# A change to a kernel

A Trainium2 kernel in raw Bass. Each change is traced through the code before it is run; then its result is given, and at the end why.

## The inputs

From the reference program:

~~~python
D_MODEL = 1024
BATCH = 1
SEQ = 2048
DEPTH = 1
DEC_BATCH = 8
DEC_SEQ = 8
PAST_LEN = 4096
PAGE_SIZE = 128
HEAD_DIM = 64
N_GROUPS = 3
WINDOWS = (128, 512, 2048)
DILATIONS = (1, 4, 16)
N_BACK = 128
HEADS_PER_GROUP = D_MODEL // 128
A_HEADS = N_GROUPS * HEADS_PER_GROUP
A_QKV = A_HEADS * HEAD_DIM
A_OUT = HEADS_PER_GROUP * HEAD_DIM
ATTN_BLOCK = 128
ATTN_SCALE = HEAD_DIM ** -0.5
B_HEADS = D_MODEL // 256
B_F_HEAD = 128
B_I_HEAD = D_MODEL // (2 * B_HEADS)
B_F = B_HEADS * B_F_HEAD
B_I = B_HEADS * B_I_HEAD
B_OUT = B_I
CHUNK = 64
IN_COLS = 3 * A_QKV + A_OUT + 2 * B_F + B_I + B_OUT + 2 * D_MODEL
EPS = 1e-6
kernel_name = 'hybrid_dilated_attn_hgrn2_decode_step'
_drawn_inputs = setup_inputs
def setup_inputs(seed: int = 0) -> dict:
    key = jax.random.key(seed)
    ks = jax.random.split(key, 20)
    def nrm(k, shape, s):
        return jax.random.normal(k, shape, jnp.float32) * s
    kv_shape = lambda g: (DEPTH, DEC_BATCH, min(WINDOWS[g], PAST_LEN), 2, HEADS_PER_GROUP, HEAD_DIM)
    return {
        'x_prompt': nrm(ks[0], (BATCH, SEQ, D_MODEL), 1.0),
        'x_sample': nrm(ks[1], (DEC_BATCH, DEC_SEQ, D_MODEL), 1.0),
        'cache_kv_g0': nrm(ks[2], kv_shape(0), 1.0),
        'cache_kv_g1': nrm(ks[3], kv_shape(1), 1.0),
        'cache_kv_g2': nrm(ks[4], kv_shape(2), 1.0),
        'state_hgrn': nrm(ks[5], (DEPTH, DEC_BATCH, B_HEADS, B_F_HEAD, B_I_HEAD), 0.3),
        'c_prompt': nrm(ks[6], (BATCH, D_MODEL), 1.0),
        'c_sample': nrm(ks[7], (DEC_BATCH, D_MODEL), 1.0),
        'norm_gain': 1.0 + nrm(ks[8], (DEPTH, D_MODEL), 0.1),
        'w_ada': nrm(ks[9], (DEPTH, D_MODEL, 3 * D_MODEL), 0.5 * D_MODEL ** -0.5),
        'b_ada': nrm(ks[10], (DEPTH, 3 * D_MODEL), 0.01),
        'w_in': nrm(ks[11], (DEPTH, D_MODEL, IN_COLS), D_MODEL ** -0.5),
        'q_norm_gain': 1.0 + nrm(ks[12], (DEPTH, HEAD_DIM), 0.1),
        'k_norm_gain': 1.0 + nrm(ks[13], (DEPTH, HEAD_DIM), 0.1),
        'hgrn_lb_logits': nrm(ks[14], (DEPTH + 1, B_F), 0.5),
        'hgrn_out_norm_gain': 1.0 + nrm(ks[15], (DEPTH, B_I_HEAD), 0.1),
        'w_branch_a': nrm(ks[16], (DEPTH, A_OUT, D_MODEL), A_OUT ** -0.5),
        'w_branch_b': nrm(ks[17], (DEPTH, B_OUT, D_MODEL), B_OUT ** -0.5),
        'w_out': nrm(ks[18], (DEPTH, D_MODEL, D_MODEL), D_MODEL ** -0.5),
    }
def setup_inputs(seed=0):
    import zlib
    import numpy as np
    out = dict(_drawn_inputs(seed))
    spreads = {}
    factors = {'cache_kv_g0': 8.0,
     'cache_kv_g1': 4.667,
     'cache_kv_g2': 25.456,
     'q_norm_gain': 8.0,
     'hgrn_out_norm_gain': 5.418}
    for name, (base, spread) in spreads.items():
        noise = np.random.default_rng([zlib.crc32(name.encode()), seed]).standard_normal(out[name].shape)
        drawn = base * np.exp(spread * noise) if base else spread * noise
        out[name] = __import__('jax').numpy.asarray(drawn.astype(out[name].dtype))
    for name, factor in factors.items():
        out[name] = (out[name] * factor).astype(out[name].dtype)
    return out
~~~

## The kernel

This version passes the check below. Parts that the changes do not touch are left out, as marked.

~~~python
from contextlib import ExitStack
import concourse.bass as bass
from concourse import mybir
ALU = mybir.AluOpType
ACT = mybir.ActivationFunctionType
F32 = mybir.dt.float32
F32R = mybir.dt.float32r
U32 = mybir.dt.uint32
AX = mybir.AxisListType
P = 128
D = 1024
KD = D // P
SEQ = 2048
SB, ST = 8, 8
NS = SB * ST
NT = SEQ + NS
G = 3
DIL = (1, 4, 16)
PAIRS = 4
HD = 64
BLK = SEQ // P
# ... lines 22 to 24 left out
CH = 512
NCH = SEQ // CH
ORow = 132
# ... lines 28 to 32 left out
        return r + 4 * P * b, 4, b > 0
    return i, 16, False
def first_signals(pool, sems):
    for sem in sems:
        pool.sem_inc(sem, 1)
def phase_input(nc, t, dr):
    DVE_KD = 5
    with ExitStack() as ctx:
        sb = lambda name, *a: ctx.enter_context(nc.sbuf_tensor("input_" + name, *a))
# ... lines 42 to 48 stand in the diff
        c_rec = sb("c_rec", [P, KD, 9], F32)
        c_act = sb("c_act", [P, KD, 9], F32)
        b_sb = sb("b_sb", [P, 24], F32)
        gain_sb = sb("gain_sb", [P, KD], F32)
        ones_d = sb("ones_d", [P, P], F32)
        w_ada = [sb(f"w_ada{i}", [P, KD, CH], F32) for i in range(2)]
        x_sb = [sb(f"x_sb{i}", [P, KD, CH], F32) for i in range(2)]
        x_sq = sb("x_sq", [P, KD, CH], F32)
        log_ms = sb("log_ms", [P, CH], F32)
        rstd = sb("rstd", [P, CH], F32)
        ada_ps, gate_ps = ps("ada_ps", [P, 56, 9], F32), ps("gate_ps", [P, 56, 9], F32)
        ss_ps = ps("ss_ps", [P, CH], F32)
        small = sem("small_loaded")
        w_in = [sem(f"w_ada_loaded{i}") for i in range(2)]
# ... lines 63 to 67 left out
        hT, mod, gate = t["hT"], t["mod"], t["gate"]
        xs = dr["xT"]
        with nc.Block() as block:
            @block.gpsimd
            def _(pool):
                first_signals(pool, sems)
            @block.sync
            def _(sp):
# ... lines 76 to 84 left out
                def load_w(c):
                    if c >= 2:
                        sp.wait_ge(ada_done, 1 + c - 1)
                    sp.dma_start(w_ada[c % 2][:, :, :], dr["w_ada"][c]).then_inc(w_in[c % 2], 16)
# ... lines 89 to 93 left out
            def _(pe):
                def sums(c):
# ... lines 96 to 101 left out
                def vectors(c):
                    pe.wait_ge(w_in[c % 2], 1 + 16 * (c // 2 + 1))
# ... lines 104 to 114 left out
            def _(act):
                act.preload_act_table_set("natural_log_exp_and_others")
                act.wait_ge(small, 1 + 64)
                act.activation(c_exp[:, :, :], c_sb[:, :, :], ACT.Exp, scale=-1.0).then_inc(c_done, 1)
# ... lines 119 to 122 left out
                def leave(nth, xn, n):
                    act.wait_ge(ss_done, 1 + nth)
                    act.wait_ge(xn_done, 1 + xn)
                    act.activation(log_ms[:, 0:n], ss_ps[:, 0:n], ACT.Ln, bias=t["eps"][:, 0:1]).then_inc(ms_done, 1)
                    act.wait_ge(ms_done, 1 + nth)
                    act.activation(rstd[:, 0:n], log_ms[:, 0:n], ACT.Exp, scale=-0.5).then_inc(r_done, 1)
# ... lines 129 to 138 left out
            def _(dve):
                dve.wait_ge(c_done, 1 + 1)
                dve.tensor_scalar(c_rec[:, :, :], c_exp[:, :, :], 1.0, None, ALU.add).then_inc(steps, 1)
                dve.wait_ge(steps, 1 + 1)
                dve.reciprocal(c_exp[:, :, :], c_rec[:, :, :]).then_inc(steps, 1)
                dve.wait_ge(steps, 1 + 2)
                dve.tensor_tensor(c_act[:, :, :], c_exp[:, :, :], c_sb[:, :, :], ALU.mult).then_inc(silu_done, 1)
                def normed(c):
                    n = CH if c < NCH else NS
                    dve.wait_ge(r_done, 1 + c + 1)
                    dve.tensor_tensor(hT[:, :, c * CH:c * CH + n], x_sb[c % 2][:, :, 0:n],
                                      rstd[:, 0:n].unsqueeze(1).broadcast_to([P, KD, n]), ALU.mult).then_inc(xn_done, 1)
# ... lines 151 to 153 left out
                dve.tensor_tensor(mod[:, :, :], ada_ps[:, 0:16, :], b_sb[:, 0:16].unsqueeze(2).broadcast_to([P, 16, 9]),
                                  ALU.add).then_inc(steps, 1)
                dve.wait_ge(steps, 1 + 3)
                dve.tensor_scalar(mod[:, 8:16, :], mod[:, 8:16, :], 1.0, None, ALU.add).then_inc(steps, 1)
                dve.wait_ge(steps, 1 + 4)
                dve.tensor_tensor(mod[:, 8:16, :], mod[:, 8:16, :], gain_sb[:, :].unsqueeze(2).broadcast_to([P, 8, 9]),
                                  ALU.mult).then_inc(mod_done, 1)
# ... lines 161 to 163 left out
                for k in range(DVE_KD):
                    dve.tensor_scalar(hT[:, k, 0:SEQ], hT[:, k, 0:SEQ], mod[:, 8 + k, 0:1], mod[:, k, 0:1],
                                      ALU.mult, ALU.add).then_inc(h_done, 1)
                per_token = lambda a: a.unsqueeze(3).broadcast_to([P, KD, SB, ST])
                split = lambda a: a.rearrange("p k (b t) -> p k b t", t=ST)
                dve.tensor_tensor(split(x_sb[0][:, :, 0:NS]), split(hT[:, :, SEQ:NT]), per_token(mod[:, 8:16, 1:9]),
                                  ALU.mult).then_inc(steps, 1)
                dve.wait_ge(steps, 1 + 5)
                dve.tensor_tensor(split(hT[:, :, SEQ:NT]), split(x_sb[0][:, :, 0:NS]), per_token(mod[:, 0:8, 1:9]),
                                  ALU.add).then_inc(h_done, 1)
# ... lines 174 to 179 stand in the diff
        sb = lambda name, *a: ctx.enter_context(nc.sbuf_tensor("attention_" + name, *a))
        ps = lambda name, *a: ctx.enter_context(nc.psum_tensor("attention_" + name, *a))
        sems = []
        def sem(name):
            sems.append(ctx.enter_context(nc.semaphore("attention_" + name)))
            return sems[-1]
        hT = t["hT"]
        w_sb = [sb(f"w_{x}", [P, KD, P], F32) for x in "qkv"]
        qk = [[sb(f"{x}T{g}", [P, NT], F32) for g in range(G)] for x in "qk"]
        v_sb = [sb(f"v{g}", [P, BLK + 1, 2, HD + 1], F32) for g in range(G)]
        dist = [sb(f"dist{g}", [P, 2, 2 * P], F32) for g in range(G)]
# ... lines 191 to 196 left out
        o_out = sb("o_out", [P, BLK, ORow], F32)
        gains = sb("gains", [P, 2], F32)
        ident, ones_h = t["ident"], sb("ones_h", [P, P], F32)
        u_ps = [ps(f"u_ps{i}", [P, CH], F32) for i in range(3)]
        ss_ps = ps("ss_ps", [P, CH], F32)
        s_ps = [ps(f"s_ps{h}", [P, 2 * P], F32) for h in range(2)]
        t_ps = ps("t_ps", [P, 4, P], F32)
        o_ps = ps("o_ps", [P, 2, HD + 1], F32)
        const_in = sem("const_loaded")
        w_in = [sem(f"w_{x}_loaded") for x in "qkv"]
        dist_in = sem("dist_loaded")
        ones_set, gain_set = sem("ones_set"), sem("gain_set")
        unit_done, sq_done, ss_done, ms_done, r_done, evac_done = (sem(n) for n in
            ("unit_done", "sq_done", "ss_done", "ms_done", "r_done", "evac_done"))
# ... lines 211 to 213 left out
        half_out = [sem(f"o_half{i}_stored") for i in range(2)]
        kv_out = sem("kv_stored")
        KV = 16 * 5
        def project_unit(pe, g, n, i):
# ... lines 218 to 222 left out
            if j == 0:
                pe.wait_ge(w_in[kind], 1 + n * 16 + 16)
# ... lines 225 to 229 left out
            elif j < NCH:
                for b in range(4):
                    lo, step, _ = block_tokens(g, 4 * j + b)
# ... lines 233 to 238 left out
            mm.then_inc(unit_done, 1)
# ... lines 240 to 246 left out
        def square_unit(act, n, i):
# ... lines 248 to 250 left out
            act.wait_ge(unit_done, 1 + n * UNITS + (i + 1))
            act.wait_ge(ss_done, 1 + n * 10 + i)
            act.activation(sq[:, 0:w], u_ps[i % 3][:, 0:w], ACT.Square).then_inc(sq_done, 1)
        def root(act, n, i):
# ... lines 255 to 261 left out
            act.activation(rstd[:, 0:w], log_ms[:, 0:w], ACT.Exp, scale=-0.5).then_inc(r_done, 1)
        def leave_unit(dve, g, n, i):
            kind, j = divmod(i, 5)
            u = u_ps[i % 3]
            if i == 0:
                dve.wait_ge(kv_out, 1 + (n - 1) * KV if not isinstance(n, int) or n > 1 else 0)
# ... lines 268 to 280 left out
        def key_range(g, i):
            lo, step, before = block_tokens(g, i)
            first = 0 if before else 1
            return lo - (0 if first else P * step), step, first
        def score(pe, g, a, i):
# ... lines 286 to 288 left out
            lo, step, _ = block_tokens(g, i)
            klo, _, first = key_range(g, i)
# ... lines 291 to 295 left out
        def turn(pe, g, a, i):
            pe.wait_ge(exp_done, 1 + a * 32 + (2 * i + 2))
            pe.wait_ge(copy_done, 1 + a * 16 + i)
            first = key_range(g, i)[2]
# ... lines 300 to 303 left out
        def weigh(pe, g, a, i):
            pe.wait_ge(copy_done, 1 + a * 16 + (i + 1))
            pe.wait_ge(o_done, 1 + a * 16 + i)
            first = key_range(g, i)[2]
# ... lines 308 to 312 left out
        def largest(dve, g, a, i):
# ... lines 314 to 318 left out
            first = key_range(g, i)[2]
# ... lines 320 to 325 left out
        def weights(act, g, a, i):
            act.wait_ge(t_done, 1 + a * 16 + i)
            first = key_range(g, i)[2]
# ... lines 329 to 332 left out
        def copy_turned(act, g, a, i):
            act.wait_ge(t_done, 1 + a * 16 + (i + 1))
            act.wait_ge(pv_done, 1 + a * 16 + i)
            first = key_range(g, i)[2]
# ... lines 337 to 400 left out
        def sp_stage(sp, g, jp, a, ng, njp, n, last):
            mg, mjp = ((ng + 1), njp) if n is not None and ng < 2 else (0, jp if n is None else njp + 1)
            load = n is not None and not last
# ... lines 404 to 420 left out
        def stages(eng, stage):
            stage(eng, None, None, None, 0, 0, 0, False)
            def pair(jp, last):
                for g in range(G):
                    ng, njp = ((g + 1), jp) if g < 2 else (0, jp + 1)
                    n = jp * 3 + (g + 1)
                    if last and g == 2:
                        ng = njp = n = None
                    stage(eng, g, jp, jp * 3 + g, ng, njp, n, last and g == 1)
# ... lines 430 to 432 left out
        with nc.Block() as block:
            @block.sync
            def _(sp):
                sp.wait_ge(ones_set, 1 + G)
                sp.dma_start(gains[:, :], dr["qk_gain"]).then_inc(const_in, 16)
                sp.dma_start(ones_h[:, :], dr["ones_h"]).then_inc(const_in, 16)
                load_distances(sp, 0, 0)
                for kind in range(3):
                    load_weights(sp, 0, 0, kind)
                stages(sp, sp_stage)
                sp.wait_ge(kv_out, 1 + 12 * KV)
                sp.wait_ge(half_out[0], 1 + 12 * 32)
                sp.wait_ge(half_out[1], 1 + 12 * 32)
            @block.gpsimd
            def _(pool):
                first_signals(pool, sems)
                for g in range(G):
                    pool.memset(v_sb[g][:, :, :, HD:HD + 1], 1.0).then_inc(ones_set, 1)
            @block.tensor
            def _(pe):
                pe.wait_ge(const_in, 1 + 32)
                pe.wait_ge(ones_set, 1 + G)
                stages(pe, lambda e, g, jp, a, ng, njp, n, last: pe_stage(e, g, a, ng, n))
            @block.scalar
            def _(act):
                act.preload_act_table_set("natural_log_exp_and_others")
                stages(act, lambda e, g, jp, a, ng, njp, n, last: act_stage(e, g, a, ng, n))
            @block.vector
            def _(dve):
                dve.wait_ge(const_in, 1 + 32)
                dve.tensor_scalar(gains[:, 0:1], gains[:, 0:1], -(HD ** -0.5), None, ALU.mult).then_inc(gain_set, 1)
                dve.wait_ge(gain_set, 1 + 1)
                stages(dve, lambda e, g, jp, a, ng, njp, n, last: dve_stage(e, g, a, ng, n))
def phase_sample(nc, t, dr):
    COLS = 3 * CH + P + 3 * ST
    GROUP_OF_BANK = (1, 2, 2, 0)
    QJ = G * HD + 2 * ST
    with ExitStack() as ctx:
        sb = lambda name, *a: ctx.enter_context(nc.sbuf_tensor("sample_" + name, *a))
        ps = lambda name, *a: ctx.enter_context(nc.psum_tensor("sample_" + name, *a))
        sems = []
        def sem(name):
            sems.append(ctx.enter_context(nc.semaphore("sample_" + name)))
            return sems[-1]
# ... lines 477 to 506 left out
        bank = lambda c: slice(c * CH, min((c + 1) * CH, COLS))
        with nc.Block() as block:
            @block.gpsimd
            def _(pool):
                first_signals(pool, sems)
            @block.sync
            def _(sp):
# ... lines 514 to 533 left out
            def _(pe):
# ... lines 535 to 577 left out
            def _(act):
                act.preload_act_table_set("natural_log_exp_and_others")
                with act.Fori(0, SB // 2) as i:
                    act.wait_ge(least_done, 1 + i + 1)
                    act.wait_ge(inv_done, 1 + i)
                    act.activation(probs[:, :], probs[:, :], ACT.Exp, scale=-1.0, bias=least[:, 0:1],
                                   accum_out=total[:, 0:1]).then_inc(exp_done, 1)
                    for r in range(4):
                        act.wait_ge(t_done, 1 + i * 4 + (r + 1))
                        act.wait_ge(pv_done, 1 + i)
                        n = 4 if r < 3 else 1
                        act.copy(probsT[:, 4 * r:4 * r + n, :], t_ps[r % 2][:, 0:n, :]).then_inc(copy_done, 1) if r < 3 else \
                            act.copy(probsT[:, 12:13, :], t_ps[1][:, 0:1, :])
                    act.copy(probsT[0:G * ST, KEYS, :], t_ps[1][0:G * ST, 1, :]).then_inc(copy_done, 1)
            @block.vector
            def _(dve):
# ... lines 594 to 624 left out
def phase_hgrn(nc, t, dr):
    with ExitStack() as ctx:
        sb = lambda name, *a: ctx.enter_context(nc.sbuf_tensor("hgrn_" + name, *a))
        ps = lambda name, *a: ctx.enter_context(nc.psum_tensor("hgrn_" + name, *a))
        sems = []
        def sem(name):
            sems.append(ctx.enter_context(nc.semaphore("hgrn_" + name)))
            return sems[-1]
        hT = t["hT"]
# ... lines 634 to 662 left out
        w_in = [sem(f"w{k}_loaded") for k in range(3)]
# ... lines 664 to 670 left out
        width = lambda j: CH if j < 4 else NS
        cols = lambda j: slice(j * CH, j * CH + width(j))
# ... lines 673 to 972 left out
        def new_states(dve, h):
# ... lines 974 to 979 left out
            for b in range(2):
                part = s_new[:, 4 * b:4 * b + 4, :]
                last = dve.tensor_tensor(part, part, l_ps[b][:, :, :], ALU.subtract)
# ... lines 983 to 1010 left out
        with nc.Block() as block:
            @block.gpsimd
            def _(pool):
                first_signals(pool, sems)
                heads(pool, pool_step)
            @block.sync
            def _(sp):
                for dst, src in ((level[:, :, :], "level"), (seq[:, :], "seq_s"), (ones_i[:, :], "ones_i"),
                                 (o_gain[:, :], "o_gain"), (lb2[:, :, :], "lb")):
                    sp.dma_start(dst, dr[src]).then_inc(const_in, 16)
                for kind in range(3):
                    sp.dma_start(w_sb[kind][:, :, :], dr["w_b"][0, kind]).then_inc(w_in[kind], 16)
                heads(sp, sp_step)
                sp.wait_ge(state_out, 1 + 16 * BH)
                sp.wait_ge(s_new_out, 1 + 16 * BH)
            @block.tensor
            def _(pe):
                pe.wait_ge(const_in, 1 + 80)
                heads(pe, pe_step)
            @block.scalar
            def _(act):
                act.preload_act_table_set("natural_log_exp_and_others")
                act.wait_ge(s["lb_steps"], 1 + 2)
                act.activation(lb_e[:, :, :], lb2[:, :, :], ACT.Exp).then_inc(s["lb_steps"], 1)
                heads(act, act_step)
            @block.vector
            def _(dve):
# ... lines 1038 to 1055 left out
def phase_join(nc, t, dr):
    UNITS = 10
    UNITS_OF_STEP = ((0,), (1,), (2,), (3, 4), (5,), (6,), (7,), (8, 9))
    SMALL, STEPS = 7, 5
    with ExitStack() as ctx:
        sb = lambda name, *a: ctx.enter_context(nc.sbuf_tensor("join_" + name, *a))
        ps = lambda name, *a: ctx.enter_context(nc.psum_tensor("join_" + name, *a))
        sems = []
        def sem(name):
            sems.append(ctx.enter_context(nc.semaphore("join_" + name)))
            return sems[-1]
        hT, oT_a, oT_b = t["hT"], t["oT_a"], t["oT_b"]
# ... lines 1068 to 1078 left out
        w_in = [sem(f"w{i}_loaded") for i in range(2)]
        diff_done, e_done, small, sums, t_done, copy_done, s_copied = (sem(n) for n in
            ("diff_done", "e_done", "small", "sums", "t_done", "copy_done", "s_copied"))
        z_done, clamp_done, eu_done, log_done, max_done, sig_done, silu_done, x_done = (sem(n) for n in
            ("z_done", "clamp_done", "eu_done", "log_done", "max_done", "sig_done", "silu_done", "x_done"))
        def cols(u):
            c = u % 5
            return slice(c * CH, c * CH + (CH if c < NCH else NS))
        def width(u):
            return CH if u % 5 < NCH else NS
# ... lines 1089 to 1096 left out
        def clamp_z(dve, n0, i, u):
            nth = i * UNITS + (n0 + u)
# ... lines 1099 to 1102 left out
        def log_z(act, n0, i, u):
            nth = i * UNITS + (n0 + u + 1)
# ... lines 1105 to 1109 left out
        def larger_z(dve, n0, i, u):
            nth = i * UNITS + (n0 + u + 1)
# ... lines 1112 to 1115 left out
        def sigmoid_z(act, n0, i, u):
            nth = i * UNITS + (n0 + u + 1)
# ... lines 1118 to 1120 left out
        def silu_z(dve, n0, i, u):
            nth = i * UNITS + (n0 + u + 1)
# ... lines 1123 to 1169 left out
        with nc.Block() as block:
            @block.gpsimd
            def _(pool):
                first_signals(pool, sems)
                with pool.Fori(0, 2) as i:
                    for u in range(UNITS):
                        apply_z(pool, 0, i, u, oT_b)
                pool.wait_ge(copy_done, 1 + BLK)
                pool.wait_ge(s_copied, 1 + 1)
                with pool.Fori(0, 2) as i:
                    for u in range(UNITS):
                        apply_z(pool, 2 * UNITS, i, u, oT_a)
            @block.sync
            def _(sp):
                w_of = lambda n: dr["w_b"][n, 3] if n < BH else dr["w_za"][n - BH]
                src = dr["sums"].rearrange("g j (b p) c -> b p (g j) c", p=P)
                sp.dma_start(w_z[0][:, :, :], w_of(0)).then_inc(w_in[0], 16)
                sp.dma_start(w_z[1][:, :, :], w_of(1)).then_inc(w_in[1], 16)
                for b in range(BLK):
                    if b >= 2:
                        sp.wait_ge(sums, 1 + STEPS * (b - 1))
                    sp.dma_start(rows[b % 2][:, :, :].rearrange("p (a h) c -> p a (h c)", h=2), src[b]).then_inc(rows_in[b % 2], 16)
                    if b in (5, 9):
                        n = b // 4 + 1
                        sp.wait_ge(z_done, 1 + 5 * (n - 1))
                        sp.dma_start(w_z[n % 2][:, :, :], w_of(n)).then_inc(w_in[n % 2], 16)
                for n in range(4, 8):
                    sp.wait_ge(z_done, 1 + 5 * (n - 1))
                    sp.dma_start(w_z[n % 2][:, :, :], w_of(n)).then_inc(w_in[n % 2], 16)
            @block.tensor
            def _(pe):
                with pe.Fori(0, 2) as i:
                    for j in range(8):
                        for u in UNITS_OF_STEP[j]:
                            project_z(pe, 0, i, u, 16)
                        if j:
                            turn(pe, i, j - 1)
                    turn(pe, i, 7)
                with pe.Fori(0, 2) as i:
                    for u in range(UNITS):
                        project_z(pe, 2 * UNITS, i, u, 48)
            @block.scalar
            def _(act):
                act.preload_act_table_set("natural_log_exp_and_others")
                with act.Fori(0, 2) as i:
                    for j in range(8):
                        act.wait_ge(diff_done, 1 + i * 8 + (j + 1))
                        act.activation(wgt[:, :], wgt[:, :], ACT.Exp).then_inc(e_done, 1)
# ... lines 1218 to 1229 left out
            def _(dve):
                dve.tensor_copy(oT_a[:, :, SEQ:NT], t["oT_s"][:, :, :]).then_inc(s_copied, 1)
                with dve.Fori(0, 2) as i:
# ... lines 1233 to 1243 left out
                with dve.Fori(0, 2) as i:
# ... lines 1245 to 1248 left out
                        larger_z(dve, 2 * UNITS, i, u)
                    silu_z(dve, 2 * UNITS, i, UNITS - 1)
def phase_merge(nc, t, dr):
    UNITS = 10
    with ExitStack() as ctx:
        sb = lambda name, *a: ctx.enter_context(nc.sbuf_tensor("merge_" + name, *a))
        ps = lambda name, *a: ctx.enter_context(nc.psum_tensor("merge_" + name, *a))
        sems = []
# ... lines 1257 to 1277 stand in the diff
            def _(pool):
                first_signals(pool, sems)
            @block.sync
            def _(sp):
                load(sp, 0, 0)
                load(sp, 1, 1)
                def iteration(i, last):
                    for u in range(UNITS):
                        sp.wait_ge(m_done, 1 + i * UNITS + (u + 1))
                        sp.dma_start(dr["merged"][i * 2 + u // 5, :, cols(u)], out[u % 2][:, 0:width(u)]) \
                          .then_inc(stored[u % 2], 16)
                        if u % 5 == 4 and not last:
                            load(sp, i * 2 + (u // 5 + 2), u // 5)
                with sp.Fori(0, 3) as i:
                    iteration(i, False)
                iteration(3, True)
                for b in range(2):
                    sp.wait_ge(stored[b], 1 + 4 * 5 * 16)
            @block.tensor
# ... lines 1297 to 1337 stand in the diff
def phase_output(nc, t, dr):
    HALF = KD // 2
    with ExitStack() as ctx:
        sb = lambda name, *a: ctx.enter_context(nc.sbuf_tensor("output_" + name, *a))
        ps = lambda name, *a: ctx.enter_context(nc.psum_tensor("output_" + name, *a))
        sems = []
        def sem(name):
            sems.append(ctx.enter_context(nc.semaphore("output_" + name)))
            return sems[-1]
        gate = t["gate"]
        m_raw = [sb(f"m_raw{i}", [P, HALF, CH], F32) for i in range(2)]
        m_high, m_low = sb("m_high", [P, KD, NT], F32R), sb("m_low", [P, KD, NT], F32R)
        w_raw = [sb(f"w_raw{i}", [P, KD, P], F32) for i in range(2)]
        w_high = [sb(f"w_high{i}", [P, KD, P], F32R) for i in range(2)]
        w_low = [sb(f"w_low{i}", [P, KD, P], F32R) for i in range(2)]
        y_sb = [sb(f"y{i}", [P, NT], F32) for i in range(2)]
        gated = sb("gated", [P, NS], F32)
        gate_c = sb("gate_c", [P, 9], F32)
        banks = [ps(f"bank{i}", [P, CH], F32) for i in range(5)]
        m_in = [sem(f"m{i}_loaded") for i in range(2)]
        w_in = [sem(f"w{i}_loaded") for i in range(2)]
        x_in = [sem(f"x{i}_loaded") for i in range(2)]
        stored = [sem(f"y{i}_stored") for i in range(2)]
        m_high_done, m_low_done, w_high_done, w_low_done = (sem(n) for n in
            ("m_high_done", "m_low_done", "w_high_done", "w_low_done"))
        mm_done, y_done, gc_done, g_done = sem("mm_done"), sem("y_done"), sem("gc_done"), sem("g_done")
        width = lambda u: CH if u < NCH else NS
        cols = lambda u: slice(u * CH, u * CH + width(u))
        def tiles(eng, tile):
            tile(eng, 0, 0, 0, True, False)
# ... lines 1368 to 1373 left out
        def merged_high(act, u):
            for b, nth, k, c, n in halves_of(u):
                act.wait_ge(m_in[b], 1 + 16 * (nth + 1))
                act.copy(m_high[:, k, c], m_raw[b][:, :, 0:n]).then_inc(m_high_done, 1)
        def merged_low(dve, u):
            for b, nth, k, c, n in halves_of(u):
                dve.wait_ge(m_high_done, 1 + 2 * nth + (b + 1))
                dve.tensor_tensor(m_low[:, k, c], m_raw[b][:, :, 0:n], m_high[:, k, c], ALU.subtract) \
                   .then_inc(m_low_done, 1)
        def weights_high(act, m, b, nth):
            act.wait_ge(w_in[b], 1 + nth * 16 + 16)
            if not isinstance(m, int) or m >= 2:
                act.wait_ge(mm_done, 1 + m * 5 - 5)
            act.copy(w_high[b][:, :, :], w_raw[b][:, :, :]).then_inc(w_high_done, 1)
        def weights_low(dve, m, b):
            dve.wait_ge(w_high_done, 1 + m + 1)
            dve.tensor_tensor(w_low[b][:, :, :], w_raw[b][:, :, :], w_high[b][:, :, :], ALU.subtract) \
               .then_inc(w_low_done, 1)
        def pe_tile(pe, m, b, nth, first, last):
            pe.wait_ge(w_low_done, 1 + m + 1)
            for u in range(5):
                bank = banks[u][:, 0:width(u)]
                if not first:
                    pe.wait_ge(y_done, 1 + m * 5 + (u - 4))
                if first:
                    pe.wait_ge(m_low_done, 1 + 2 * (u + 1))
                for k in range(KD):
                    high, low = m_high[:, k, cols(u)], m_low[:, k, cols(u)]
                    pe.matmul(bank, w_high[b][:, k, :], high, start=(k == 0), stop=False)
                    pe.matmul(bank, w_high[b][:, k, :], low, start=False, stop=False)
                    mm = pe.matmul(bank, w_low[b][:, k, :], high, start=False, stop=(k == KD - 1))
                mm.then_inc(mm_done, 1)
        def act_tile(act, m, b, nth, first, last):
            if first:
                weights_high(act, 0, 0, 0)
                for u in range(5):
                    merged_high(act, u)
                weights_high(act, 1, 1, 0)
            elif not last:
                weights_high(act, m + 1, 1 - b, nth if b == 0 else nth + 1)
            act.wait_ge(y_done, 1 + m * 5 + 5)
            act.dma_start(dr["yT"][m], y_sb[b][:, :]).then_inc(stored[b], 16)
        def dve_tile(dve, m, b, nth, first, last):
# ... lines 1417 to 1419 left out
            dve.wait_ge(x_in[b], 1 + nth * 16 + 16)
            dve.wait_ge(g_done, 1 + m)
            dve.tensor_copy(gate_c[:, :], gate[:, bass.ds(m, 1), :].rearrange("p a c -> p (a c)")).then_inc(gc_done, 1)
            dve.wait_ge(gc_done, 1 + m + 1)
            for u in range(5):
                y, bank = y_sb[b][:, cols(u)], banks[u]
# ... lines 1426 to 1430 left out
                if u < NCH:
                    dve.scalar_tensor_tensor(out=y, in0=bank[:, :], scalar=gate_c[:, 0:1], in1=y,
                                             op0=ALU.mult, op1=ALU.add).then_inc(y_done, 1)
                else:
                    dve.tensor_tensor(gated[:, :].rearrange("p (b t) -> p b t", t=ST),
                                      bank[:, 0:NS].rearrange("p (b t) -> p b t", t=ST),
                                      gate_c[:, 1:9].unsqueeze(2).broadcast_to([P, SB, ST]), ALU.mult).then_inc(g_done, 1)
                    dve.wait_ge(g_done, 1 + m + 1)
                    dve.tensor_tensor(y, gated[:, :], y, ALU.add).then_inc(y_done, 1)
        def load_weights(sp, m, b):
            if not isinstance(m, int):
                sp.wait_ge(w_low_done, 1 + m - 1)
            sp.dma_start(w_raw[b][:, :, :], dr["w_o"][m]).then_inc(w_in[b], 16)
        def load_x(sp, m, b, nth):
            if not isinstance(m, int):
                sp.wait_ge(stored[b], 1 + nth * 16)
            sp.dma_start(y_sb[b][:, :], dr["xT"][:, m, :]).then_inc(x_in[b], 16)
        with nc.Block() as block:
            @block.gpsimd
            def _(pool):
                first_signals(pool, sems)
            @block.sync
            def _(sp):
                load_weights(sp, 0, 0)
                for u in range(5):
                    for b, nth, k, c, n in halves_of(u):
                        if nth:
                            sp.wait_ge(m_low_done, 1 + 2 * nth + (b - 1))
                        sp.dma_start(m_raw[b][:, :, 0:n], dr["merged"].rearrange("k p t -> p k t")[:, k, c]).then_inc(m_in[b], 16)
                    if u == 0:
                        load_x(sp, 0, 0, 0)
                load_weights(sp, 1, 1)
                load_x(sp, 1, 1, 0)
                with sp.Fori(0, 3) as i:
                    for b in range(2):
                        load_weights(sp, i * 2 + (b + 2), b)
                        load_x(sp, i * 2 + (b + 2), b, i + 1)
            @block.tensor
            def _(pe):
                tiles(pe, pe_tile)
            @block.scalar
            def _(act):
                act.preload_act_table_set("natural_log_exp_and_others")
                tiles(act, act_tile)
                for b in range(2):
                    act.wait_ge(stored[b], 1 + 64)
            @block.vector
            def _(dve):
                tiles(dve, dve_tile)
def decoder_step(nc, dr):
    with ExitStack() as whole:
        t = {}
        def keep(ctx, name, shape):
            t[name] = ctx.enter_context(nc.sbuf_tensor(name, shape, F32))
# ... lines 1485 to 1487 left out
        const_in = whole.enter_context(nc.semaphore("const_loaded"))
        with nc.Block() as block:
            @block.sync
            def _(sp):
                sp.dma_start(t["ident"][:, :], dr["ident"]).then_inc(const_in, 16)
                sp.dma_start(t["eps"][:, :], dr["eps"]).then_inc(const_in, 16)
                sp.wait_ge(const_in, 32)
        with ExitStack() as ctx:
            keep(ctx, "mod", [P, 16, 9])
# ... lines 1497 to 1502 stand in the diff
            phase_hgrn(nc, t, dr)
            keep(ctx, "oT_a", [P, PAIRS, NT])
            phase_join(nc, t, dr)
            phase_merge(nc, t, dr)
        phase_output(nc, t, dr)
BIG = 1.0e30
def _tables(np):
    c = {}
# ... lines 1511 to 1513 left out
    half = np.arange(P) // HD
    c["ones_h"] = (half[:, None] == half[None, :]).astype(np.float32) / HD
    c["ones_i"] = np.full((P, P), 1.0 / P, np.float32)
    slopes = (2.0 ** (-8.0 * (np.arange(24) + 1) / 24)).astype(np.float32).reshape(G, 8)
    delta = np.arange(P)[:, None] + P - np.arange(2 * P)[None, :]
    dist = np.empty((PAIRS, G, P, 2, 2 * P), np.float32)
    for g in range(G):
# ... lines 1521 to 1555 left out
def kernel(x_prompt, x_sample, cache_kv_g0, cache_kv_g1, cache_kv_g2, state_hgrn, c_prompt, c_sample,
# ... lines 1557 to 1568 left out
    keys.append(kv[1].reshape(SB, P, 4, 2, CH).transpose(0, 2, 1, 3, 4))
    keys.append(kv[2].reshape(SB, P, 16, 2, CH)[:, :, :8].transpose(0, 2, 1, 3, 4))
    keys.append(kv[0].reshape(SB, 1, P, 2, CH))
    keys = np.concatenate(keys, axis=1)
    ins = {
        "xT": x.T.reshape(KD, P, NT).transpose(1, 0, 2),
# ... lines 1575 to 1578 left out
        "w_qkv": w[0:36].reshape(3, G, PAIRS, P, KD, P).transpose(2, 1, 0, 3, 4, 5),
        "w_za": w[36:40],
        "w_b": w[40:56].reshape(4, BH, P, KD, P).transpose(1, 0, 2, 3, 4),
        "w_g": w[56:72].reshape(2, 8, P, KD, P).transpose(1, 0, 2, 3, 4),
        "w_br": np.stack([tiles(A(w_branch_a)[0]), tiles(A(w_branch_b)[0])], axis=1),
# ... lines 1584 to 1587 left out
        "kT_c": keys[:, :, :, 0].reshape(SB, KEYS * P, 4, P).transpose(0, 3, 2, 1),
        "v_c": keys[:, :, :, 1].transpose(0, 2, 1, 3),
        "state": A(state_hgrn)[0].transpose(1, 2, 0, 3),
    }
    ins.update(_tables(np))
    outs = {
        "yT": (8, P, NT), "kT_p0": (4, P, P), "kT_p1": (4, P, 512), "kT_p2": (4, P, SEQ),
        "v_p0": (4, P, 1, 2, 65), "v_p1": (4, P, 4, 2, 65), "v_p2": (4, P, 16, 2, 65),
        "kT_s0": (4, P, NS), "kT_s1": (4, P, NS), "kT_s2": (4, P, NS),
# ... lines 1597 to 1603 stand in the diff
        arrays["in_" + name] = np.ascontiguousarray(a)
        dr[name] = nc.dram_tensor("in_" + name, a.shape, mybir.dt.from_np(a.dtype), kind="ExternalInput").ap()
    for name, shape in outs.items():
        dr[name] = nc.dram_tensor("out_" + name, shape, F32, kind="ExternalOutput").ap()
    for name, shape in scratch.items():
        dr[name] = nc.dram_tensor("scratch_" + name, shape, F32).ap()
    decoder_step(nc, dr)
    r = run(nc, [arrays], core_ids=[0]).results[0]
    o = {name: r["out_" + name] for name in outs}
    y = o["yT"].transpose(2, 0, 1).reshape(NT, D)
    head = lambda a: a.reshape(1, -1, 8, HD)
    kv_p, kv_s = [], []
    for g, W in enumerate((P, 512, SEQ)):
# ... lines 1617 to 1619 left out
        kv_p.append(np.stack([k.reshape(1, 1, W, 8, HD), v.reshape(1, 1, W, 8, HD)], axis=3))
        k = o[f"kT_s{g}"].transpose(2, 0, 1).reshape(1, SB, ST, 8, HD)
        v = o[f"v_s{g}"].transpose(1, 0, 2).reshape(1, SB, ST, 8, HD)
        kv_s.append(np.stack([k, v], axis=3))
    return (y[:SEQ].reshape(1, SEQ, D), y[SEQ:].reshape(SB, ST, D), *kv_p,
            o["state_p"].reshape(1, 1, BH, P, P), *kv_s, o["state_s"].transpose(2, 0, 1, 3).reshape(1, SB, BH, P, P))
~~~

## The check

Each version is built for the chip and then run in the instruction-level simulator with its race detector on. The run must end, and the outputs must be finite and agree with the reference within bounds. A version can fail by a data race, a semaphore race, a deadlock, NaN or inf, wrong values, a read of memory that it has not written, or a refusal by the build. The simulator fills memory that was never written with NaN and refuses most reads of bytes that still belong to an earlier tile. The race detector takes semaphore waits and drains, with what follows from them, as order. Queue order serves between TensorE's matmuls and transposes, except in the row-tile case below; on another engine it does not order a compute instruction's write after an earlier compute instruction's read, whatever the distance. It also counts as data races, when nothing orders them, two engines on one PSUM bank and 32-partition quadrant, reads included; two matmuls from different row tiles of one tiling mode into one bank and quadrant; and two Pool instructions in which different Q7 cores both read or both write the same 16 partitions, the cores being counted from each operand's start partition. A wait on an engine's compute instruction covers its earlier compute instructions. Most reads of SBUF or PSUM bytes last written under another tensor's name are refused, padding included.

## Change 1, to the kernel above

~~~diff
--- before.py
+++ after.py
@@ -42,7 +42,7 @@
         ps = lambda name, *a: ctx.enter_context(nc.psum_tensor("input_" + name, *a))
         sems = []
         def sem(name):
-            sems.append(ctx.enter_context(nc.semaphore("input_" + name)))
+            sems.append(nc.alloc_semaphore(name="input_" + name))
             return sems[-1]
         c_sb = sb("c_sb", [P, KD, 9], F32)
         c_exp = sb("c_exp", [P, KD, 9], F32)
@@ -174,6 +174,151 @@
                 dve.wait_ge(ada_done, 1 + 6)
                 dve.tensor_tensor(gate[:, :, :], gate_ps[:, 0:8, :], b_sb[:, 16:24].unsqueeze(2).broadcast_to([P, 8, 9]),
                                   ALU.add).then_inc(steps, 1)
+        with nc.Block() as block:
+            @block.gpsimd
+            def _(pool):
+                nc.clear_and_free_semaphores(sems)
+def phase_gates(nc, t, dr):
+    TILES = 16
+    with ExitStack() as ctx:
+        sb = lambda name, *a: ctx.enter_context(nc.sbuf_tensor("gates_" + name, *a))
+        ps = lambda name, *a: ctx.enter_context(nc.psum_tensor("gates_" + name, *a))
+        sems = []
+        def sem(name):
+            sems.append(nc.alloc_semaphore(name="gates_" + name))
+            return sems[-1]
+        hT = t["hT"]
+        WIDTHS = ((CH, CH), (CH, CH, NS))
+        LO, COLS = (0, SEQ // 2), (SEQ // 2, SEQ // 2 + NS)
+        h_high, h_low = sb("h_high", [P, KD, COLS[1]], F32R), sb("h_low", [P, KD, COLS[1]], F32R)
+        w_raw = [sb(f"w_raw{i}", [P, KD, P], F32) for i in range(2)]
+        w_high = [sb(f"w_high{i}", [P, KD, P], F32R) for i in range(2)]
+        w_low = [sb(f"w_low{i}", [P, KD, P], F32R) for i in range(2)]
+        out = [sb(f"out{i}", [P, COLS[1]], F32) for i in range(2)]
+        banks = [[ps(f"bank{i}_{u}", [P, CH], F32) for u in range(3)] for i in range(2)]
+        w_in = [sem(f"w_raw{i}_loaded") for i in range(2)]
+        stored = [sem(f"out{i}_stored") for i in range(2)]
+        h_high_done, h_low_done, w_high_done, w_low_done, unit_done, e_done, one_done, sig_done = (sem(n) for n in
+            ("h_high_done", "h_low_done", "w_high_done", "w_low_done", "unit_done", "e_done", "one_done", "sig_done"))
+        def units(half, n):
+            return n * 2 if half == 0 else (n - TILES) * 3 + 2 * TILES
+        def all_tiles(eng, tile):
+            def pair(half, i, first=False, last=False):
+                for b in range(2):
+                    tile(eng, half, i, b, first and b == 0, last and b == 1)
+            pair(0, 0, first=True)
+            with eng.Fori(1, TILES // 2) as i:
+                pair(0, i)
+            with eng.Fori(TILES // 2, TILES - 1) as i:
+                pair(1, i)
+            pair(1, TILES - 1, last=True)
+        def split_w_high(act, half, n, b, nth):
+            act.wait_ge(w_in[b], 1 + nth * 16 + 16)
+            if not isinstance(n, int) or n >= 2:
+                act.wait_ge(unit_done, 1 + units(half, n - 1))
+            act.copy(w_high[b][:, :, :], w_raw[b][:, :, :]).then_inc(w_high_done, 1)
+        def split_w_low(dve, n, b):
+            dve.wait_ge(w_high_done, 1 + n + 1)
+            dve.tensor_tensor(w_low[b][:, :, :], w_raw[b][:, :, :], w_high[b][:, :, :], ALU.subtract).then_inc(w_low_done, 1)
+        def pe_tile(pe, half, i, b, first, last):
+            n = i * 2 + b
+            pe.wait_ge(w_low_done, 1 + n + 1)
+            if not first:
+                pe.wait_ge(e_done, 1 + units(half, n - 1) + (half == 1 and b == 0))
+            for u, w in enumerate(WIDTHS[half]):
+                pe.wait_ge(h_low_done, 1 + 2 * half + (u + 1))
+                bank, c = banks[b][u][:, 0:w], slice(u * CH, u * CH + w)
+                for k in range(KD):
+                    pe.matmul(bank, w_high[b][:, k, :], h_high[:, k, c], start=(k == 0), stop=False)
+                    pe.matmul(bank, w_high[b][:, k, :], h_low[:, k, c], start=False, stop=False)
+                    mm = pe.matmul(bank, w_low[b][:, k, :], h_high[:, k, c], start=False, stop=(k == KD - 1))
+                mm.then_inc(unit_done, 1)
+        def act_tile(act, half, i, b, first, last):
+            n = i * 2 + b
+            if not last:
+                split_w_high(act, half, n + 1, 1 - b, i + b)
+            act.wait_ge(stored[b], 1 + i * 16)
+            for u, w in enumerate(WIDTHS[half]):
+                act.wait_ge(unit_done, 1 + units(half, n) + (u + 1))
+                act.activation(out[b][:, u * CH:u * CH + w], banks[b][u][:, 0:w], ACT.Exp, scale=-1.0).then_inc(e_done, 1)
+        def dve_tile(dve, half, i, b, first, last):
+            n = i * 2 + b
+            if not last:
+                split_w_low(dve, n + 1, 1 - b)
+            for u, w in enumerate(WIDTHS[half]):
+                nth, e = units(half, n) + (u + 1), out[b][:, u * CH:u * CH + w]
+                dve.wait_ge(e_done, 1 + nth)
+                dve.tensor_scalar(e, e, 1.0, None, ALU.add).then_inc(one_done, 1)
+                dve.wait_ge(one_done, 1 + nth)
+                dve.reciprocal(e, e).then_inc(sig_done, 1)
+        def split_h_high(act, half):
+            for u, w in enumerate(WIDTHS[half]):
+                if half:
+                    act.wait_ge(unit_done, 1 + 2 * TILES)
+                act.copy(h_high[:, :, u * CH:u * CH + w], hT[:, :, LO[half] + u * CH:LO[half] + u * CH + w]) \
+                   .then_inc(h_high_done, 1)
+        def split_h_low(dve, half):
+            for u, w in enumerate(WIDTHS[half]):
+                dve.wait_ge(h_high_done, 1 + 2 * half + (u + 1))
+                c = slice(u * CH, u * CH + w)
+                dve.tensor_tensor(h_low[:, :, c], hT[:, :, LO[half] + u * CH:LO[half] + u * CH + w], h_high[:, :, c],
+                                  ALU.subtract).then_inc(h_low_done, 1)
+        def with_h(eng, split, tile):
+            def pair(half, i, last=False):
+                for b in range(2):
+                    tile(eng, half, i, b, False, last and b == 1)
+            split(eng, 0)
+            pair(0, 0)
+            with eng.Fori(1, TILES // 2) as i:
+                pair(0, i)
+            split(eng, 1)
+            with eng.Fori(TILES // 2, TILES - 1) as i:
+                pair(1, i)
+            pair(1, TILES - 1, last=True)
+        def load(sp, tile, n, b):
+            if not isinstance(n, int) or n >= 2:
+                sp.wait_ge(w_low_done, 1 + n - 1)
+            sp.dma_start(w_raw[b][:, :, :], dr["w_g"][tile, b]).then_inc(w_in[b], 16)
+        def store(sp, half, tile, n, b):
+            sp.wait_ge(sig_done, 1 + units(half, n + 1))
+            sp.dma_start(dr["gates"][b, tile, :, LO[half]:LO[half] + COLS[half]], out[b][:, 0:COLS[half]]).then_inc(stored[b], 16)
+        with nc.Block() as block:
+            @block.gpsimd
+            def _(pool):
+                first_signals(pool, sems)
+            @block.sync
+            def _(sp):
+                for b in range(2):
+                    load(sp, 0, b, b)
+                for half in range(2):
+                    with sp.Fori(0, TILES // 2 - 1) as i:
+                        for b in range(2):
+                            load(sp, i + 1, i * 2 + (half * TILES + 2 + b), b)
+                        for b in range(2):
+                            store(sp, half, i, i * 2 + (half * TILES + b), b)
+                    if half == 0:
+                        for b in range(2):
+                            load(sp, 0, TILES + b, b)
+                    for b in range(2):
+                        store(sp, half, TILES // 2 - 1, half * TILES + TILES - 2 + b, b)
+                for b in range(2):
+                    sp.wait_ge(stored[b], 1 + 16 * TILES)
+            @block.tensor
+            def _(pe):
+                all_tiles(pe, pe_tile)
+            @block.scalar
+            def _(act):
+                act.preload_act_table_set("natural_log_exp_and_others")
+                split_w_high(act, 0, 0, 0, 0)
+                with_h(act, split_h_high, act_tile)
+            @block.vector
+            def _(dve):
+                split_w_low(dve, 0, 0)
+                with_h(dve, split_h_low, dve_tile)
+        with nc.Block() as block:
+            @block.gpsimd
+            def _(pool):
+                nc.clear_and_free_semaphores(sems)
 def phase_attention(nc, t, dr):
     UNITS = 15
     with ExitStack() as ctx:
@@ -1257,21 +1402,19 @@
         def sem(name):
             sems.append(ctx.enter_context(nc.semaphore("merge_" + name)))
             return sems[-1]
-        hT = t["hT"]
         branch = (t["oT_a"], t["oT_b"])
-        w_g = [sb(f"w_g{i}", [P, 2, KD, P], F32) for i in range(2)]
+        gates = [sb(f"gates{i}", [P, 2, NT], F32) for i in range(2)]
         w_br = [sb(f"w_br{i}", [P, 2, 4, P], F32) for i in range(2)]
-        gates, prod = sb("gates", [P, 2, CH], F32), sb("prod", [P, 2, CH], F32)
+        prod = sb("prod", [P, 2, CH], F32)
         out = [sb(f"out{i}", [P, CH], F32) for i in range(2)]
-        banks = [ps(f"banks{i}", [P, 4, CH], F32) for i in range(2)]
+        banks = [ps(f"banks{i}", [P, 2, CH], F32) for i in range(2)]
         w_in = [sem(f"w{i}_loaded") for i in range(2)]
         stored = [sem(f"out{i}_stored") for i in range(2)]
-        g_done, br_done, e_done, one_done, rec_done, prod_done, m_done = (sem(n) for n in
-            ("g_done", "br_done", "e_done", "one_done", "rec_done", "prod_done", "m_done"))
+        br_done, prod_done, m_done = sem("br_done"), sem("prod_done"), sem("m_done")
         cols = lambda u: slice(u % 5 * CH, u % 5 * CH + width(u))
         width = lambda u: CH if u % 5 < NCH else NS
         def load(sp, tile, b):
-            sp.dma_start(w_g[b][:, :, :, :], dr["w_g"][tile].rearrange("a p k c -> p a k c")).then_inc(w_in[b], 16)
+            sp.dma_start(gates[b][:, :, :], dr["gates"][:, tile].rearrange("a p t -> p a t")).then_inc(w_in[b], 16)
             sp.dma_start(w_br[b][:, :, :, :], dr["w_br"][tile].rearrange("a p k c -> p a k c")).then_inc(w_in[b], 16)
         with nc.Block() as block:
             @block.gpsimd
@@ -1297,41 +1440,23 @@
             def _(pe):
                 with pe.Fori(0, 4) as i:
                     for u in range(UNITS):
-                        pe.wait_ge(m_done, 1 + i * UNITS + max(u - 1, 0))
+                        pe.wait_ge(prod_done, 1 + i * UNITS + max(u - 1, 0))
                         if u % 5 == 0:
                             pe.wait_ge(w_in[u // 5], 1 + i * 32 + 32)
                         for a in range(2):
-                            for k in range(KD):
-                                mm = pe.matmul(banks[u % 2][:, a, 0:width(u)], w_g[u // 5][:, a, k, :], hT[:, k, cols(u)],
-                                               start=(k == 0), stop=(k == KD - 1))
-                        mm.then_inc(g_done, 1)
-                        for a in range(2):
                             for k in range(4):
-                                mm = pe.matmul(banks[u % 2][:, 2 + a, 0:width(u)], w_br[u // 5][:, a, k, :],
+                                mm = pe.matmul(banks[u % 2][:, a, 0:width(u)], w_br[u // 5][:, a, k, :],
                                                branch[a][:, k, cols(u)], start=(k == 0), stop=(k == 3))
                         mm.then_inc(br_done, 1)
-            @block.scalar
-            def _(act):
-                act.preload_act_table_set("natural_log_exp_and_others")
-                with act.Fori(0, 4) as i:
-                    for u in range(UNITS):
-                        act.wait_ge(g_done, 1 + i * UNITS + (u + 1))
-                        act.wait_ge(prod_done, 1 + i * UNITS + u)
-                        act.activation(gates[:, :, 0:width(u)], banks[u % 2][:, 0:2, 0:width(u)], ACT.Exp, scale=-1.0) \
-                            .then_inc(e_done, 1)
             @block.vector
             def _(dve):
                 with dve.Fori(0, 4) as i:
                     for u in range(UNITS):
                         nth, w = i * UNITS + (u + 1), width(u)
-                        g = gates[:, :, 0:w]
-                        dve.wait_ge(e_done, 1 + nth)
-                        dve.tensor_scalar(g, g, 1.0, None, ALU.add).then_inc(one_done, 1)
-                        dve.wait_ge(one_done, 1 + nth)
-                        dve.reciprocal(g, g).then_inc(rec_done, 1)
-                        dve.wait_ge(rec_done, 1 + nth)
                         dve.wait_ge(br_done, 1 + nth)
-                        dve.tensor_tensor(prod[:, :, 0:w], banks[u % 2][:, 2:4, 0:w], g, ALU.mult).then_inc(prod_done, 1)
+                        dve.wait_ge(m_done, 1 + i * UNITS + u)
+                        dve.tensor_tensor(prod[:, :, 0:w], banks[u % 2][:, :, 0:w], gates[u // 5][:, :, cols(u)],
+                                          ALU.mult).then_inc(prod_done, 1)
                         dve.wait_ge(prod_done, 1 + nth)
                         dve.wait_ge(stored[u % 2], 1 + i * 80 + 16 * (u // 2))
                         dve.tensor_tensor(out[u % 2][:, 0:w], prod[:, 0, 0:w], prod[:, 1, 0:w], ALU.add).then_inc(m_done, 1)
@@ -1497,6 +1622,7 @@
             keep(ctx, "oT_s", [P, PAIRS, NS])
             keep(ctx, "hT", [P, KD, NT])
             phase_input(nc, t, dr)
+            phase_gates(nc, t, dr)
             phase_attention(nc, t, dr)
             phase_sample(nc, t, dr)
             keep(ctx, "oT_b", [P, BH, NT])
@@ -1597,7 +1723,7 @@
         "v_s0": (4, NS, P), "v_s1": (4, NS, P), "v_s2": (4, NS, P),
         "state_p": (BH, P, P), "state_s": (BH, P, SB, P),
     }
-    scratch = {"sums": (G, PAIRS, SEQ, ORow), "qT_s": (PAIRS, G, P, NS), "merged": (8, P, NT)}
+    scratch = {"gates": (2, 8, P, NT), "sums": (G, PAIRS, SEQ, ORow), "qT_s": (PAIRS, G, P, NS), "merged": (8, P, NT)}
     nc = bacc.Bacc("TRN2", target_bir_lowering=False, num_devices=1)
     arrays, dr = {}, {}
     for name, a in ins.items():
~~~

### Trace

1. Hunks, in order.
 - `phase_input`: semaphores now come from `nc.alloc_semaphore`. A second Block on Pool calls `nc.clear_and_free_semaphores(sems)`.
 - New `phase_gates`: buffers `h_high`, `h_low`, `w_raw`, `w_high`, `w_low`, `out`; six PSUM banks; twelve semaphores; stores to `dr["gates"]`.
 - `phase_merge` setup: `w_g` and `hT` go, `gates` becomes two [P,2,NT] buffers, `banks` shrinks to [P,2,CH], and four semaphores go.
 - `phase_merge` engines: the gate matmuls and the whole ACT block go; PE waits on `prod_done`; DVE gains a wait on `m_done`.
 - `decoder_step` calls the new phase, and scratch gains `"gates": (2, 8, P, NT)`.

2. Clears. Is an increment still in flight when the clear runs? The last DVE instruction in `phase_input` increments `steps`, and nothing printed waits on it. The clear sits in a later Block. The Block boundary already orders work: SP alone waits `const_in` to 32, yet ACT reads `t["eps"]` in the next Block. `gate`, written by that last DVE instruction, is likewise read in `phase_output`. In the gates phase SP waits `stored[b]` to 257, which is 16 stores of 16 each plus 1, and ACT waits for every `w_in` load. No DMA increment remains open. After the clear, Pool's `first_signals` adds 1 in the next phase's Block, and every wait carries the `1 +`.

3. Space.
 - Gates phase: `h_high` and `h_low` take 8*1088*4 = 34816 bytes each; the three weight pairs 24576; `out` 8704. That is 102912, plus `hT` 67584 and small tensors, near 173 KB of about 212992.
 - Merge: `hT`, `oT_a` and `oT_b` take 135168; `gates` 33792, `w_br` 8192, `prod` 4096, `out` 4096; near 188 KB.
 - PSUM: six banks, then four. Each `banks[b][u]` is exactly 2 KiB, so each is its own bank.

4. Counting function. `units(0,n)` = 2n, and `units(1,n)` = 3(n-16)+32. `units(0,16)` = 32 and `units(1,16)` = 32 agree, and `units(1,32)` = 80 = 32+48. The loops give n = 0,1; 2..15; 16..29; 30,31, the same on PE, ACT and DVE.

5. PE reuse of banks. Tile n needs the exps of tile n-2 finished. For n = 2 the wait is 1+`units(0,1)` = 3, two exps of tile 0. For n = 16, is `units(1,15)` = 29 short of the required 30? The term `(half == 1 and b == 0)` makes it 30. n = 17 gives 32, all of half 0. n = 18 gives 35+1 = 36, one exp beyond tile 16. Can that block? It needs unit 0 of tile 17, which PE has already computed. ACT reaches it after splitting weight 18, which needs only `unit_done` 35 and load 18. No cycle arises there.

6. Weights. `load` of n waits `w_low_done` for tile n-2. DVE reached that after `w_high_done`, so both readers of `w_raw[b]` are finished. ACT's `split_w_high(n+1, 1-b, i+b)`: at i = 0, b = 0 it waits `w_in[1]` for 17; at b = 1, `w_in[0]` for 33; at i = 7, b = 1, `w_in[0]` for 1+8*16+16 = 145, the ninth load. The `unit_done` wait at n = 16 is `units(0,15)` = 30, tiles 0..14, so the last reader of `w_high[0]` is finished. At n = 17 it is 32. `w_low[b]` follows through `w_high_done`. Only one load per `w_in` semaphore is in flight.

7. Change of half. `split_h_high(act, 1)` waits `unit_done` for 33, every half-0 matmul. DVE's `h_low` write waits `h_high_done` 4, which follows that wait. DVE's half-0 reads of `h_high` precede ACT's overwrite through `h_low_done`, PE and `unit_done`. PE's half-1 waits are 4, 5, 6 of `h_low_done`, whose total is 1+5. Columns are 1024+1024 = 2048 to 2112 for the last unit, inside `hT`.

8. Does SP's order deadlock? SP issues loads 0,1, then 2,3, stores 0,1, loads 4,5. Load 3 waits for `w_low` of tile 1, made in `dve_tile(0)` before any store. Store 1 needs `dve_tile(1)`, whose split uses load 2, already issued. Load 5 needs `w_low` 3 and hence load 3. At the seam, load 17 needs `w_low` 15, made in `dve_tile(14)`; stores 14 and 15 follow, and `act_tile(15)` needs load 16, issued before. Load 19 needs `w_low` 17, made in `dve_tile(16)`; ACT gets there once PE finishes tile 15, whose wait covers exps of tiles 0..13. The final store waits 81, which 80 reciprocals plus the first signal reach.

9. `out` reuse. ACT waits `stored[b]` for 1+16i: at i = 1 one store, at i = 8 eight, at i = 15 fifteen. The store itself waited on `sig_done`, so the exp, add and reciprocal on those bytes are ordered. DVE separates add and reciprocal with `one_done` at `nth`, a real wait, which a dependent pair on DVE needs by the Trainium skill's VectorE page.

10. Values and operands. ACT rounds to F32R, DVE subtracts into F32R, and PE sums high*high, high*low and low*high, as `phase_output` does. Matmul operands are both F32R, accumulating in fp32; each unit opens with `start=(k == 0)` in its own bank. `dr["w_g"]` is (8,2,P,KD,P), so `[tile, b]` is the [P,KD,P] weight of gate b. The store goes to `[b, tile]`, columns 0:1024 and 1024:2112, for tiles 0..7, so all of `gates` is written. exp(-x), +1 and reciprocal is the sigmoid removed from merge.

11. Merge waits. Removing ACT removes `g_done`, `e_done`, `one_done` and `rec_done`. PE at unit N overwrites the bank of N-2, needing N-1 products: u = 5 waits 1+10i+4, exactly that; u = 0 waits 10i, stronger but reachable. DVE reads `gates[u // 5]` with no `w_in` wait of its own. PE waits `w_in[u // 5]` for 1+32i+32, covering both loads, before the matmul that signals `br_done`, and DVE waits on that. `prod` reuse is closed by `m_done` at 1+10i+u. The reload follows `m_done` of the fifth unit, after `prod_done` of it, so `gates` and `w_br` reads are over. `stored` counts remain 80 per i and parity.

12. The product takes one PSUM input of two banks and one SBUF input, both starting at partition 0. The VectorE limit of one PSUM tensor input, which the Trainium skill's PSUM page states, holds. PE then writes only the other pair of banks.

13. No fault is found. The riskiest new access is PE overwriting `banks[0]` at tile 16 across the change of half; the `(half == 1 and b == 0)` term in the `e_done` wait closes it. DVE's read of `gates` in merge is next, closed by `br_done` after PE's `w_in` wait. What remains open is how the builder treats the clear helper and the bool in a register expression. A pass is the forecast.

Verdict before the run: it passes the check (chance of passing: 85 in 100).

### Result

The version failed with a semaphore race.

~~~text
SemaphoreRace: Activation (I-1188) increments semaphore 107:gates_w_high_done from 2 to 3 and is not ordered after DVE (I-1348)'s wait for it >= 2, which can be met by Pool (I-489) (incremented it to 1) and also by this update: on hardware the wait may pass after either.
~~~

## Trying a fix

The DVE wait for `gates_w_high_done` >= 2 is `split_w_low(dve, 0, 0)`. It means to count Pool's first signal and ACT's copy of weight 0. ACT's copy of weight 1 makes the count 3, but before it ACT waits only on `w_in[0]` and `w_in[1]`. Pool signals those before `w_high_done`, so both copies may come before Pool's signal and meet the wait as 0+1+1. The new `split_w_high` omitted the order. A repair must place each copy after DVE's previous wait; `w_low_done` at `1 + n` does so. The same slip threatens `w_low_done`, `unit_done`, `e_done` and `sig_done`: their first increments need Pool's signals first. `sig_done` is signalled last, so one wait for it on PE, ACT and DVE covers all twelve.

~~~diff
--- before.py
+++ after.py
@@ -214,4 +214,5 @@
             pair(1, TILES - 1, last=True)
         def split_w_high(act, half, n, b, nth):
+            act.wait_ge(w_low_done, 1 + n)
             act.wait_ge(w_in[b], 1 + nth * 16 + 16)
             if not isinstance(n, int) or n >= 2:
@@ -306,12 +307,15 @@
             @block.tensor
             def _(pe):
+                pe.wait_ge(sig_done, 1)
                 all_tiles(pe, pe_tile)
             @block.scalar
             def _(act):
                 act.preload_act_table_set("natural_log_exp_and_others")
+                act.wait_ge(sig_done, 1)
                 split_w_high(act, 0, 0, 0, 0)
                 with_h(act, split_h_high, act_tile)
             @block.vector
             def _(dve):
+                dve.wait_ge(sig_done, 1)
                 split_w_low(dve, 0, 0)
                 with_h(dve, split_h_low, dve_tile)
~~~

ACT's copy n now follows `w_low` of tile n-1, which DVE makes after the wait in the message. That split is in `dve_tile` n-2 and needs only an earlier ACT copy, so no cycle forms, the seam at 16 included. DVE waits for `sig_done` itself before raising it, so the new waits add no semaphore race. Counts and space stay as they were. A fault in the clears or in merge could still show, since the first message may have hidden it. Chance of passing: 77 in 100.

The patched version passed the check.

The pass confirms that the added waits end the reported race; the patched version was not run on a chip. They add more order than needed: ACT's `sig_done` wait already puts both copies after Pool's signal. "A repair must place each copy after DVE's previous wait" is false, since order after the counted increments suffices. For n = 1 the split stands before `dve_tile`, not in it. For later n, "needs only an earlier ACT copy" leaves out that DVE reaches the split only after ACT's exps of tiles before n-2; ACT issues those before copy n, so there is still no cycle. The `w_low_done` wait gives up overlap of ACT's split with DVE's previous one. No hunk was tested alone.

## Why change 1 failed

An increment that a wait did not count is safe when ordered after the wait or after the increments that the wait counted, and ACT's second here was neither; `first_signals` signals in creation order. The phase is new, so nothing guarded these lines before. In the old merge, PE first waited on `m_done`, the last signal there.

By the code, this pair harms no data on a chip. Either combination contains ACT's first increment, and a late Pool signal only delays DVE. Only the checker objects.

The trace in hindsight. Step 2 left the gap at "Pool's `first_signals` adds 1 in the next phase's Block, and every wait carries the `1 +`". That sentence is true, but the step took the offset as sufficient and never asked whether Pool's increment precedes the engines' own. Step 6 followed `w_high_done` only for buffer reuse and did not ask what else could make up DVE's count. Setting the `sems` creation order beside ACT's first waits would have shown the gap. Step 13's "No fault is found" and its forecast of a pass were therefore wrong.

Step 7 has the same omission for `h_high_done`. ACT's two half-0 increments have nothing from DVE before them, and DVE waits for 2. In the patched version ACT's `sig_done` wait puts both after Pool's signal.

`phase_output` has a similar `w_high_done` without such a wait. Its protection is likely that later `m_raw` loads wait on `m_low_done`, so DVE's progress precedes ACT's second weight split; the head of `dve_tile` is left out.

To carry over. When a new phase starts each semaphore with a separate Pool increment, check whether a producer's first increments are ordered after that signal, or each increment which a wait does not count is ordered after that wait: either order is enough. Waiting for the last of Pool's signals before an engine's first work supplies that order here.
